# A change to a kernel

A Trainium2 kernel in raw Bass for eight cores. Each change is traced through the code before it is run; then its result is given, and at the end why.

## The inputs

From the reference program:

~~~python
D_MODEL = 1024
BATCH = 8
SEQ = 2048
DEPTH = 2
HEAD_DIM = 64
SWA_Q_HEADS = 8
SWA_KV_HEADS = 2
SWA_WINDOW = 128
MOBA_HEADS = 8
MOBA_BLOCK = 256
MOBA_TOPK = 3
MOBA_Q_CHUNK = 32
D_FF = 4 * D_MODEL
ROPE_THETA = 10000.0
NORM_EPS = 1e-6
NEG_INF = -1e30
SWA_Q_W = SWA_Q_HEADS * HEAD_DIM
SWA_KV_W = SWA_KV_HEADS * HEAD_DIM
MOBA_W = MOBA_HEADS * HEAD_DIM
IN_SPLITS = [SWA_Q_W, SWA_KV_W, SWA_KV_W, MOBA_W, MOBA_W, MOBA_W, D_MODEL, D_MODEL]
IN_W = int(sum(IN_SPLITS))
IN_OFFSETS = [int(o) for o in np.cumsum(IN_SPLITS)[:-1]]
_gather_bh = jax.vmap(jax.vmap(_take_blocks))
def setup_inputs(seed: int = 0) -> dict:
    key = jax.random.key(seed)
    ks = jax.random.split(key, 20)
    f32 = jnp.float32
    def nrm(k, shape, scale):
        return jax.random.normal(k, shape, f32) * scale
    x = jax.random.normal(ks[0], (BATCH, SEQ, D_MODEL), f32)
    c = jax.random.normal(ks[1], (BATCH, D_MODEL), f32)
    offs = jax.random.randint(ks[2], (BATCH, 1), 0, 1024, dtype=jnp.int32)
    positions = (jnp.arange(SEQ, dtype=jnp.int32)[None, :] + offs).astype(jnp.int32)
    return {
        "x": x,
        "c": c,
        "positions": positions,
        "rms_mix": 1.0 + nrm(ks[3], (DEPTH, D_MODEL), 0.05),
        "rms_mlp": 1.0 + nrm(ks[4], (DEPTH, D_MODEL), 0.05),
        "w_ada": nrm(ks[5], (DEPTH, D_MODEL, 6 * D_MODEL), 0.5 * D_MODEL ** -0.5),
        "b_ada": nrm(ks[6], (DEPTH, 6 * D_MODEL), 0.02),
        "w_in": nrm(ks[7], (DEPTH, D_MODEL, IN_W), D_MODEL ** -0.5),
        "q_norm_swa": 1.0 + nrm(ks[8], (DEPTH, HEAD_DIM), 0.05),
        "k_norm_swa": 1.0 + nrm(ks[9], (DEPTH, HEAD_DIM), 0.05),
        "q_norm_moba": 1.0 + nrm(ks[10], (DEPTH, HEAD_DIM), 0.05),
        "k_norm_moba": 1.0 + nrm(ks[11], (DEPTH, HEAD_DIM), 0.05),
        "swa_sinks": nrm(ks[12], (DEPTH, SWA_Q_HEADS), 0.5),
        "w_o_swa": nrm(ks[13], (DEPTH, SWA_Q_W, D_MODEL), SWA_Q_W ** -0.5),
        "w_o_moba": nrm(ks[14], (DEPTH, MOBA_W, D_MODEL), MOBA_W ** -0.5),
        "w_out": nrm(ks[15], (DEPTH, D_MODEL, D_MODEL), D_MODEL ** -0.5),
        "w_up": nrm(ks[16], (DEPTH, D_MODEL, D_FF), D_MODEL ** -0.5),
        "w_down": nrm(ks[17], (DEPTH, D_FF, D_MODEL), D_FF ** -0.5),
    }
~~~

## The kernel

This version passes the check below. Parts that the changes do not touch are left out, as marked.

~~~python
import numpy as np
from contextlib import ExitStack
import concourse.bass as bass
import concourse.mybir as mybir
from concourse.bass_utils import run_bass_kernel_spmd
F32 = mybir.dt.float32
BF16 = mybir.dt.bfloat16
I32 = mybir.dt.int32
AF = mybir.ActivationFunctionType
ALU = mybir.AluOpType
AX = mybir.AxisListType
D = 1024
SEQ = 2048
NT = 16
NS = 4
DFF = 4096
INW = 4352
EPS = 1e-6
# ... lines 19 to 23 left out
class Sched:
    def __init__(self):
        self.ops = []
# ... lines 27 to 30 left out
    def add(self, alts, reads=(), writes=(), dma_key=None, nbytes=0, tab=None):
# ... lines 32 to 59 left out
        self.ops.append(dict(alts=alts, eng=alts[0][0], fn=alts[0][1], dur=alts[0][2], deps=deps,
                             dma_key=dma_key, nbytes=nbytes, signal=False, vt=self.vt, tab=tab, tiles=tiles))
        return idx
    def window(self, first, t0, t1, last=None):
        ops = self.ops[first:last]
        total = sum(o['dur'] for o in ops) or 1.0
        acc = 0.0
        for o in ops:
            o['vt'] = t0 + (t1 - t0) * acc / total
            acc += o['dur']
    def schedule(self):
        ops = self.ops
# ... lines 72 to 106 left out
        SEM = 0.08
# ... lines 108 to 131 left out
        order = []
        for _ in range(n):
# ... lines 134 to 186 left out
            for j in succ[i]:
                left[j] -= 1
                pe_pe = e == 'pe' and ops[j]['eng'] == 'pe' and len(ops[j]['alts']) == 1
                rt = free[e] if pe_pe else done + SEM
# ... lines 191 to 203 left out
        self.ops = new
        self.last_writer = {k: pos[w] for k, w in self.last_writer.items()}
    def emit(self, nc, stack, final_wait_keys=()):
        ops = self.ops
# ... lines 208 to 230 left out
        sems = {e: stack.enter_context(nc.semaphore('s_' + e)) for e in ENGS if cnt[e] > 0}
        dsems = {k: stack.enter_context(nc.semaphore('d_%s' % k)) for k in dcnt}
# ... lines 233 to 236 left out
        for i, op in enumerate(ops):
# ... lines 238 to 250 left out
            for k, (v, d) in sorted(need.items(), key=lambda x: -x[1][1]):
                if kn.get(k, 0) >= v:
                    continue
                waits.append((k, v))
# ... lines 255 to 262 left out
        def run(engname, eng):
            for i in per_eng[engname]:
                op = ops[i]
                for (kind, name), v in op['waits']:
                    eng.wait_ge(dsems[name] if kind == 'd' else sems[name], v)
# ... lines 268 to 289 left out
class Tile:
# ... lines 291 to 294 left out
        self.more = more
        self.line = line
# ... lines 297 to 305 left out
    def view(self, shape, dt=F32, bank=0):
        return View(self, bank * 2048, tuple(shape), dt)
class Arena:
# ... lines 309 to 315 left out
    def view(self, off, shape, dt):
        return View(self, off, tuple(shape), dt)
class View:
    def __init__(self, arena, off, shape, dt, p0=0, p1=128, idx=None, bc=None):
        self.arena, self.off, self.shape, self.dt = arena, off, shape, dt
# ... lines 321 to 323 left out
    def __getitem__(self, key):
        if not isinstance(key, tuple):
            key = (key,)
# ... lines 327 to 352 left out
    def ap(self):
        esz = DSIZE[self.dt]
        n = int(np.prod(self.shape))
        e0 = (self.arena.base + self.off) // esz
        base = self.arena.t[self.dt][self.p0:self.p1, e0:e0 + n]
        if len(self.shape) > 1:
            names = ' '.join('d%d' % i for i in range(len(self.shape)))
            kw = {'d%d' % i: self.shape[i] for i in range(1, len(self.shape))}
            base = base.rearrange('p (%s) -> p %s' % (names, names), **kw)
        return base[(slice(None),) + tuple(self.idx)]
    @property
    def keys(self):
# ... lines 365 to 386 left out
        if self.p1 > 64:
            halves.append(1)
        return [(self.arena.name, gi, h) for gi in grains for h in halves]
class Raw:
    def __init__(self, ap, keys=()):
        self.ap = ap
        self.keys = list(keys)
TABS = {AF.Ln: 'ln', AF.Tanh: 'tanh', AF.Silu: 'silu', AF.Sin: 'sin'}
def _bc(v, where, n):
    a = v.ap
    dims = [list(x) for x in a.ap]
# ... lines 398 to 404 stand in the diff
            cb[m + 32, 128 + m] = -1.0
        else:
# ... lines 407 to 422 stand in the diff
KV = 131072
TR = 172032
SB_BYTES = 212736
def build_program(L=2):
    nc = bass.Bass("TRN2", target_bir_lowering=False)
    x_d = nc.dram_tensor("x", [SEQ, D], F32, kind="ExternalInput").ap()
    out_d = nc.dram_tensor("out", [SEQ, D], F32, kind="ExternalOutput").ap()
    pos_d = nc.dram_tensor("pos", [SEQ], I32, kind="ExternalInput").ap()
# ... lines 431 to 438 stand in the diff
    w_ob_d = nc.dram_tensor("w_o_moba", [L, 512, D], F32, kind="ExternalInput").ap()
# ... lines 440 to 463 stand in the diff
            return sb(XS0 + s * 16384 + 8192, (8, 512), BF16)
# ... lines 465 to 477 stand in the diff
        cin = sb(VB + 2064, (8,), F32)
        esink = sb(VB + 2112, (16,), F32)
        kmean = sb(VB + 2304, (4, 8), F32)
        kmpad = sb(VB + 2432, (4, 64), BF16)
# ... lines 482 to 508 stand in the diff
        rot = {}
        def nxt(name, lst):
            i = rot.get(name, 0)
            rot[name] = i + 1
            return lst[i % len(lst)]
        def fsize(v):
            a = v.ap
            n = 1
            for x in a.ap[1:] if hasattr(a, 'ap') else a.shape[1:]:
                n *= x[1] if hasattr(x, '__len__') else x
            return n
        def mms(items, after=()):
            r, w = list(after), []
            dur = 0.0
            parts = []
            for n_, (out, lhsT, rhs, start, stop) in enumerate(items):
                r += list(lhsT.keys) + list(rhs.keys)
                if not start:
                    r += list(out.keys)
                w += list(out.keys)
                nfree = fsize(rhs)
                dur += max(nfree / 2400.0, 0.05) + 0.004 if n_ == 0 else 0.03
                parts.append((out, lhsT, rhs, start, stop))
            def fn(e, parts=parts):
                ins = None
                for o, l_, rr, a, b in parts:
                    ins = e.matmul(o.ap, l_.ap, rr.ap, start=a, stop=b)
                return ins
            S.add([('pe', fn, dur)], r, w)
# ... lines 538 to 545 stand in the diff
            if eng == 'dve':
                return 0.155 + n / 960.0 / fast
            return 0.25 + n * (0.0022 if two else 0.00155)
        def act(out, in_, func, bias=None, scale=1.0):
            r = list(in_.keys)
            kw = {'scale': scale}
            d = cost('act', fsize(in_))
            if bias is not None:
                r += list(bias.keys)
                kw['bias'] = bias.ap
                d += 0.09
            S.add([('act', lambda e, o=out, i=in_: e.activation(out=o.ap, in_=i.ap, func=func, **kw), d)],
                  r, out.keys, tab=TABS.get(func))
        def tt(out, in0, in1, op, engs=('dve',), fast=1):
            def fn(e, o=out, a=in0, b=in1):
                return e.tensor_tensor(out=o.ap, in0=a.ap, in1=b.ap, op=op)
            n = fsize(out)
            S.add([(g, fn, cost(g, n, True, fast)) for g in engs], list(in0.keys) + list(in1.keys), out.keys)
        def ts(out, in0, s1, s2, op0, op1=None, engs=('dve',), fast=1):
            r = list(in0.keys)
            a1, a2 = s1, s2
            if isinstance(s1, (View, Raw)):
                r += list(s1.keys)
                a1 = s1.ap
            if isinstance(s2, (View, Raw)):
                r += list(s2.keys)
                a2 = s2.ap
            def fn(e, o=out, a=in0):
                if op1 is None:
                    return e.tensor_scalar(out=o.ap, in0=a.ap, scalar1=a1, scalar2=None, op0=op0)
                return e.tensor_scalar(out=o.ap, in0=a.ap, scalar1=a1, scalar2=a2, op0=op0, op1=op1)
            S.add([(g, fn, cost(g, fsize(out), False, fast)) for g in engs], r, out.keys)
        def stt(out, in0, sc, in1, op0, op1):
            r = list(in0.keys) + list(in1.keys)
            a = sc
            if isinstance(sc, (View, Raw)):
                r += list(sc.keys)
                a = sc.ap
            S.add([('dve', lambda e, o=out, x=in0, y=in1: e.scalar_tensor_tensor(
                out=o.ap, in0=x.ap, scalar=a, in1=y.ap, op0=op0, op1=op1), cost('dve', fsize(out)) + 0.05)], r, out.keys)
        def cp(out, in_, engs=('dve',), fast=1):
            alts = []
            n = fsize(out)
            for g in engs:
                if g == 'act':
                    alts.append((g, lambda e, o=out, i=in_: e.copy(out=o.ap, in_=i.ap), cost(g, n)))
                else:
                    alts.append((g, lambda e, o=out, i=in_: e.tensor_copy(out=o.ap, in_=i.ap), cost(g, n, False, fast)))
            S.add(alts, in_.keys, out.keys)
# ... lines 595 to 600 left out
        def dma(out, in_, eng='sp', key=None, after=()):
            n = 128 * 4 * fsize(out if isinstance(out, View) else in_)
            if key is None:
                dmac[eng] += 1
                key = '%s%d' % (eng, dmac[eng] % 28)
            S.add([(eng, lambda e, o=out.ap, i=in_.ap: e.dma_start(out=o, in_=i), 0.45 if eng == 'sp' else 1.0)],
                  list(in_.keys) + list(after), out.keys, dma_key=key, nbytes=n)
        def wdma(dst, src2d):
            dma(dst, Raw(src2d.rearrange("(kc p) c -> p kc c", p=128)), 'pool')
        ALL = [(b,) for b in range(8)]
        pool_banks = [ALL]
# ... lines 612 to 623 stand in the diff
            cp(esk[g * 64:(g + 1) * 64], SBV.view(esink.off, (L, 2, 4), F32)[g * 64:(g + 1) * 64, :, g])
        memset(kmpad, 0.0)
        def modv(l):
            return vec(l, 272, 48)
        def A1(l):
            return vec(l, 464, 8)
        def A2(l):
            return vec(l, 496, 8)
        def GAIN(l, i):
            return vec(l, 64 + i, 1) if False else sb(VB + l * 1024 + (64 + i) * 4, (1,), F32)
        def ada_group(l, g, wA):
            c0 = g * 2
            dma(wA, Raw(w_ada_d[l, :, c0 * 128:(c0 + 2) * 128].rearrange("(kc p) c -> p kc c", p=128)), 'pool')
            pm = ps((2,), more=True, line='ada')
            for j in range(2):
                for k in range(8):
                    mm(pm[:, j:j + 1], wA[:, k, j * 128:(j + 1) * 128], silc[:, k:k + 1], k == 0, k == 7)
            tt(modv(l)[:, c0:c0 + 2], pm, vec(l, 16, 48) if False else sb(VB + l * 1024 + (16 + c0) * 4, (2,), F32),
               ALU.add)
        def ada_fin(l, part):
            mv = modv(l)
            if part == 0:
# ... lines 646 to 652 stand in the diff
                     qa=sb(RW + 16384, (8, 512), BF16), qb=sb(RW + 24576, (8, 512), BF16), kva=wkva)
            wdma(w['kva'], w_in_d[l, :, 512:768])
            wdma(w['kb'], w_in_d[l, :, 1280:1792])
            wdma(w['vb'], w_in_d[l, :, 1792:2304])
            return w
        def load_wq(l, w, t):
            at(t)
            nat = sb(KV + 32768, (8, 512), BF16)
            wdma(nat, w_in_d[l, :, 0:512])
            n5 = sb(KV + 32768, (8, 2, 4, 64), BF16)
            q5 = sb(RW + 16384, (8, 4, 2, 64), BF16)
# ... lines 664 to 691 stand in the diff
            TWO_PI = float(2 * np.pi)
            cp(x, posi[:, s])
            ts(x, x, invf, None, ALU.mult)
            ts(C, x, 1.0 / TWO_PI, None, ALU.mult)
            cp(Ci, C)
            cp(C, Ci)
            stt(A_, C, -C1, x, ALU.mult, ALU.add)
            stt(A_, C, -C2, A_, ALU.mult, ALU.add)
            ts(C, A_, float(np.pi), None, ALU.is_gt)
            stt(A_, C, -TWO_PI, A_, ALU.mult, ALU.add)
# ... lines 702 to 706 left out
            return cs
        def keep_table(s, cs, after=()):
            dma(Raw(cs_d[s], ['cs%d' % s]), cs.arena.view(cs.off, (1024,), F32), 'sp', after=after)
        at(-96.0)
        load_pos(0)
        for t in range(4):
            at(-90.0 + t)
            load_x(t)
        at(-95.0)
# ... lines 716 to 722 stand in the diff
        for k in range(8):
            for j in range(16):
                mm(pm0[:, j:j + 1], first[k][:, j * 128:(j + 1) * 128], silc[:, k:k + 1], k == 0 and j == 0, k == 7 and j == 15)
        tt(modv(0)[:, 0:16], pm0, sb(VB + 16 * 4, (16,), F32), ALU.add)
        ada_fin(0, 0)
# ... lines 728 to 730 left out
        tabs += [rope_table(s) for s in range(2, 4)]
        gates = [first[5].keys, W1['kb'].keys, W1['vb'].keys]
        for t in range(4, NT):
            at(-60.0 + t)
            load_x(t, gates[t // 4 - 1])
        load_wq(0, W1, 4.0)
# ... lines 737 to 795 stand in the diff
            pin = ps((512,), more=True, line='qk')
            for k in range(8):
                mm(pin, wcols(k), h[:, k], k == 0, k == 7)
            act(sq_, pin, AF.Square)
            pm = ps((512,))
            mm(pm, Bones, sq_, True, True)
            act(r_, pm, AF.Ln, bias=epsc)
            act(r_, r_, AF.Exp, scale=-0.5)
            stt(xn_, pin, gain, r_, ALU.mult, ALU.mult)
            pr = ps((512,))
            mm(pr, Rt, xn_, True, True)
# ... lines 807 to 819 stand in the diff
            tsl = slice(tq * 128, (tq + 1) * 128)
            pva = ps((128,), more=True, line='v')
            for k in range(8):
                mm(pva, h[:, k, tsl], w['kva'][:, k, 128:256], k == 0, k == 7)
            cp(vst[:, c, 0:128], pva, engs=('act', 'dve'))
            pvb = ps((512,), more=True, line='v')
            for k in range(8):
# ... lines 827 to 834 stand in the diff
                v_block(s, p, w)
                qk_item(lambda k, p=p: w['kb'][:, k, p * 128:(p + 1) * 128], s, GAIN(l, 3), kbT[:, p, sl], cs)
            for b in range(2 * s, 2 * s + 2):
                if b > 6:
                    continue
                reduce(kmean[:, :, b:b + 1], kbT[:, :, b * 256:(b + 1) * 256])
                for p in range(4):
                    for hf in range(2):
                        h = 2 * p + hf
# ... lines 844 to 850 stand in the diff
            for p in range(4):
                qk_item(lambda k, p=p: w['qb'][:, k, p * 128:(p + 1) * 128], s, GAIN(l, 2), A[:, 4 + p], cs)
        def gate_bias(s):
            A = ATs(s)
            bt = biasT[s % 2]
            for tq in range(4):
                qsl = slice(tq * 128, (tq + 1) * 128)
                nb = (s * 4 + tq) // 2
                pgt = tile(SC1, line='sc')
                pg = pgt.view((64,))
# ... lines 861 to 873 left out
                pt = ps((128,), BF16, SC1, line='sc')
# ... lines 875 to 879 left out
        def att_stage(l, s):
# ... lines 881 to 888 left out
            for tq in range(4):
# ... lines 890 to 893 left out
                pn, pd = tn.view((512,)), td.view((512,))
                for ci, c in enumerate(chunks):
                    ts_ = tile(SC2, line='sc')
                    sc = ts_.view((2, 4, 128))
# ... lines 898 to 905 left out
                dn = nxt('den', den)
# ... lines 907 to 911 left out
            for p in range(4):
                nch = 4 * s + 4
                pn, pd = ps((512,), F32, [(4,)], line='num'), ps((512,), F32, [(5,)], line='den')
                for j in range(nch):
                    cl = j - 4 * s
                    q0 = max(cl, 0) * 128
                    sc = ps((2, 512), F32, SC2, line='sc')
# ... lines 919 to 936 left out
                dn = nxt('den', den)
# ... lines 938 to 956 left out
        def c_mix(s, w, mx):
            A, h = ATs(s), hTs(s)
            for j in range(8):
                q, jc = j // 4, (j % 4) * 128
                for gi, (wo, a0) in enumerate((('oa', 0), ('ob', 4))):
                    p1 = ps((512,), more=True, line='c')
                    for k in range(8):
                        mm(p1, w['g'][gi * 2 + q][:, k, jc:jc + 128], h[:, k], k == 0, k == 7)
                    act(ctmp[gi], p1, AF.Tanh, scale=0.5)
                    p3 = ps((512,), line='c')
                    for k in range(4):
# ... lines 968 to 985 stand in the diff
            up = [sb(bo + q * 8192, (8, 512), BF16) for q in range(2)]
            dn = [sb(bo + 16384 + q * 8192, (8, 512), BF16) for q in range(2)]
            for q in range(2):
                wdma(up[q], w_up_d[l, :, g * 1024 + q * 512:g * 1024 + (q + 1) * 512])
            for q in range(2):
                wdma(dn[q], w_dn_d[l, g * 1024:(g + 1) * 1024, q * 512:(q + 1) * 512])
            return up, dn
        def h2(s):
            return sb(KV + s * 8192, (8, 512), BF16)
        def mlp_up(s, up, u):
            for f in range(8):
# ... lines 997 to 1046 stand in the diff
            for s in range(NS):
# ... lines 1048 to 1053 stand in the diff
            c_t = [(165, 240), (240, 320), (320, 400), (400, 428)]
            def c_window(fn, t0, t1, *args):
                i0 = len(S.ops)
                fn(*args)
                S.window(i0, T + t0, T + t1)
            for s in range(NS):
                i0 = len(S.ops)
                att_stage(l, s)
                S.window(i0, T + at_t[s][0], T + at_t[s][1])
                if s > 0:
# ... lines 1064 to 1079 stand in the diff
                if g < 3:
                    MN = load_mlp(l, g + 1, T - 40.0)
                elif l + 1 < L:
                    W1 = load_w1(l + 1, T - 40.0)
                    load_wq(l + 1, W1, T - 40.0)
                for s in range(NS):
                    i0 = len(S.ops)
                    u = ubuf[un % 2]
                    un += 1
# ... lines 1089 to 1112 stand in the diff
                    MW = MN
        S.schedule()
        S.emit(nc, st, final_wait_keys=outkeys)
    nc._plan = S
# ... lines 1117 to 1122 left out
def _in_maps(x, c, positions, rms_mix, rms_mlp, b_ada, q_norm_swa, k_norm_swa, q_norm_moba, k_norm_moba,
             swa_sinks, weights):
    cb, cf = _host_consts()
    L = 2
    vecs = np.zeros((128, L * 68), np.float32)
    pidx = np.arange(128) % 64
    for l in range(L):
        o = l * 68
        vecs[:, o + 0:o + 8] = rms_mix[l].reshape(8, 128).T
        vecs[:, o + 8:o + 16] = rms_mlp[l].reshape(8, 128).T
        vecs[:, o + 16:o + 64] = b_ada[l].reshape(48, 128).T
        vecs[:, o + 64] = q_norm_swa[l][pidx]
        vecs[:, o + 65] = k_norm_swa[l][pidx]
        vecs[:, o + 66] = q_norm_moba[l][pidx]
        vecs[:, o + 67] = k_norm_moba[l][pidx]
    maps = []
# ... lines 1139 to 1145 stand in the diff
def kernel(x, c, positions, rms_mix, rms_mlp, w_ada, b_ada, w_in, q_norm_swa, k_norm_swa,
           q_norm_moba, k_norm_moba, swa_sinks, w_o_swa, w_o_moba, w_out, w_up, w_down):
    f = lambda a: np.ascontiguousarray(np.asarray(a, dtype=np.float32))
    x = f(x)
    weights = dict(w_ada=f(w_ada), w_in=f(w_in), w_o_swa=f(w_o_swa), w_o_moba=f(w_o_moba),
                   w_out=f(w_out), w_up=f(w_up), w_down=f(w_down))
    args = (f(c), np.asarray(positions), f(rms_mix), f(rms_mlp), f(b_ada), f(q_norm_swa), f(k_norm_swa),
            f(q_norm_moba), f(k_norm_moba), f(swa_sinks), weights)
    n = x.shape[0]
# ... lines 1155 to 1157 left out
~~~

## The check

Each version is built for the chip and then run in the instruction-level simulator with its race detector on. The run must end, and the outputs must be finite and agree with the reference within bounds. A version can fail by a data race, a semaphore race, a deadlock, NaN or inf, wrong values, a read of memory that it has not written, or a refusal by the build. The simulator fills memory that was never written with NaN and refuses most reads of bytes that still belong to an earlier tile.

## Change 1, to the kernel above

~~~diff
--- before.py
+++ after.py
@@ -398,7 +398,7 @@
     dims.insert(where, [0, n])
     return Raw(bass.AP(a.tensor, a.offset, dims), v.keys)
 def _host_consts():
-    cb = np.zeros((128, 768), np.float32)
+    cb = np.zeros((128, 640), np.float32)
     cb[:, 0:128] = np.eye(128, dtype=np.float32)
     for m in range(128):
         if m % 64 < 32:
@@ -407,16 +407,14 @@
             cb[m - 32, 128 + m] = 1.0
     cb[0:64, 256:320] = 1.0 / 64
     cb[64:128, 320:384] = 1.0 / 64
-    cb[:, 384:512] = 1.0 / 1024
     kk = np.arange(128)[:, None]
     qq = np.arange(128)[None, :]
-    cb[:, 512:640] = np.where(kk <= qq, 1.0, 0.0)
-    cb[:, 640:768] = np.where(kk > qq, 1.0, 0.0)
-    cf = np.zeros((128, 136), np.float32)
-    cf[:, 0:128] = np.eye(128, dtype=np.float32)
+    cb[:, 384:512] = np.where(kk <= qq, 1.0, 0.0)
+    cb[:, 512:640] = np.where(kk > qq, 1.0, 0.0)
+    cf = np.zeros((128, 8), np.float32)
     p = np.arange(128)
-    cf[:, 128] = (10000.0 ** (-((p % 32).astype(np.float32)) / 32.0)).astype(np.float32)
-    cf[:, 129] = EPS
+    cf[:, 0] = (10000.0 ** (-((p % 32).astype(np.float32)) / 32.0)).astype(np.float32)
+    cf[:, 1] = EPS
     return cb, cf
 XS0 = 0
 RW = 65536
@@ -431,8 +429,9 @@
     cT_d = nc.dram_tensor("cT", [128, 8], F32, kind="ExternalInput").ap()
     vec_d = nc.dram_tensor("vecs", [128, L * 68], F32, kind="ExternalInput").ap()
     sink_d = nc.dram_tensor("sinks", [L, 8], F32, kind="ExternalInput").ap()
-    cb_d = nc.dram_tensor("cb", [128, 768], F32, kind="ExternalInput").ap()
-    cf_d = nc.dram_tensor("cf", [128, 136], F32, kind="ExternalInput").ap()
+    cb_d = nc.dram_tensor("cb", [128, 640], F32, kind="ExternalInput").ap()
+    cf_d = nc.dram_tensor("cf", [128, 8], F32, kind="ExternalInput").ap()
+    b_ada_d = nc.dram_tensor("b_ada", [L, 6 * D], F32, kind="ExternalInput").ap()
     w_ada_d = nc.dram_tensor("w_ada", [L, D, 6 * D], F32, kind="ExternalInput").ap()
     w_in_d = nc.dram_tensor("w_in", [L, D, INW], F32, kind="ExternalInput").ap()
     w_oa_d = nc.dram_tensor("w_o_swa", [L, 512, D], F32, kind="ExternalInput").ap()
@@ -440,24 +439,24 @@
     w_out_d = nc.dram_tensor("w_out", [L, D, D], F32, kind="ExternalInput").ap()
     w_up_d = nc.dram_tensor("w_up", [L, D, DFF], F32, kind="ExternalInput").ap()
     w_dn_d = nc.dram_tensor("w_down", [L, DFF, D], F32, kind="ExternalInput").ap()
-    xsp_d = [[nc.dram_tensor("xsp%d_%d" % (l, s), [128, 8, 512], F32, kind="Internal").ap() for s in range(NS)]
-             for l in range(L)]
+    xsp_d = [nc.dram_tensor("xsp%d" % s, [128, 4, D], F32, kind="Internal").ap() for s in range(NS)]
     cs_d = [nc.dram_tensor("cs%d" % s, [128, 1024], F32, kind="Internal").ap() for s in range(NS)]
     S = Sched()
     with ExitStack() as st:
+        T0 = TR + 5376
         sbt = st.enter_context(nc.sbuf_tensor("SB", [128, SB_BYTES // 2], BF16))
         SBA = Arena('SB', sbt, 256)
         SBV = Arena('SBV', sbt, 8)
         PSA = Arena('PS', st.enter_context(nc.psum_tensor("PS", [128, 4096], F32)), 2048)
         def sb(off, shape, dt):
-            return (SBV if TR <= off < TR + 6144 else SBA).view(off, shape, dt)
+            return (SBV if TR <= off < T0 else SBA).view(off, shape, dt)
         lines = {}
         def tile(allow=None, more=False, line=None):
             return Tile(PSA, allow or pool_banks[0], more, lines.setdefault(line, [1]) if line else None)
         def ps(shape, dt=F32, allow=None, more=False, line=None):
             return tile(allow, more, line).view(shape, dt)
         def xslot(s):
-            return sb(XS0 + s * 16384, (8, 512), F32)
+            return sb(XS0 + s * 16384, (4, 1024), F32)
         def ATs(s):
             return sb(XS0 + s * 16384, (8, 512), BF16)
         def hTs(s):
@@ -465,13 +464,11 @@
         identb = sb(TR, (128,), BF16)
         Rt = sb(TR + 256, (128,), BF16)
         Bones = sb(TR + 512, (128,), BF16)
-        Oones = sb(TR + 768, (128,), BF16)
-        mL = sb(TR + 1024, (128,), BF16)
-        mU = sb(TR + 1280, (128,), BF16)
-        identf = sb(TR + 1536, (128,), F32)
-        invf = sb(TR + 2048, (1,), F32)
-        epsc = sb(TR + 2052, (1,), F32)
-        VB = TR + 2304
+        mL = sb(TR + 768, (128,), BF16)
+        mU = sb(TR + 1024, (128,), BF16)
+        invf = sb(TR + 1280, (1,), F32)
+        epsc = sb(TR + 1284, (1,), F32)
+        VB = TR + 1312
         def vec(l, off, n):
             return sb(VB + l * 1024 + off, (n,), F32)
         silc = sb(VB + 2048, (8,), BF16)
@@ -482,27 +479,29 @@
         gsb = sb(VB + 2944, (8, 8), F32)
         biasq = sb(VB + 3200, (2, 8, 8), BF16)
         rkf = sb(VB + 3456, (56,), F32)
-        T0 = TR + 6144
+        ones64 = sb(VB + 3680, (64,), BF16)
+        sums = [sb(VB + 3808 + i * 32, (4,), F32) for i in range(3)]
+        roots = [sb(VB + 3808 + i * 32 + 16, (4,), F32) for i in range(3)]
         Pb = [sb(T0 + i * 2048, (2, 512), BF16) for i in range(4)]
-        nm_r, nm_t = sb(T0 + 30464, (512,), F32), sb(T0 + 32512, (512,), F32)
-        nrm_rs = [sb(T0 + o, (512,), F32) for o in (0, 8192, 10240)]
-        nrm_t = [sb(T0 + 2048 + i * 2048, (512,), F32) for i in range(2)]
-        sqs = [sb(T0 + 6144 + i * 2048, (512,), F32) for i in range(3)]
+        xnb = [sb(T0 + 8192 + i * 2048, (1024,), BF16) for i in range(4)]
         den = [sb(T0 + 8192 + i * 2048, (512,), F32) for i in range(2)]
         biasT = [sb(T0 + 12288 + i * 1024, (512,), BF16) for i in range(2)]
-        ones64 = sb(T0 + 14336, (64,), BF16)
         esk = sb(VB + 2176, (L, 4), F32)
-        cmpo = T0 + 16384
-        mixs = [sb(T0 + 18176, (8, 512), BF16), sb(T0, (8, 512), BF16)]
-        ctmp = [sb(T0 + 26368 + i * 2048, (512,), F32) for i in range(2)]
-        wkva = sb(T0 + 30464, (8, 256), BF16)
-        ubuf = [sb(T0 + 12288 + i * 8192, (8, 512), BF16) for i in range(2)]
+        cmpo = T0 + 14336
+        mixs = [sb(T0 + 18432, (8, 512), BF16), sb(T0, (8, 512), BF16)]
+        ctmp = [sb(T0 + 26624 + i * 2048, (512,), F32) for i in range(2)]
+        gt1 = sb(T0 + 30720, (1024,), F32)
+        gt2 = sb(T0 + 26624, (1024,), F32)
+        wkva = sb(T0 + 30720, (8, 256), BF16)
+        ubuf = mixs
+        ytmp = [[sb(T0 + 16384, (512,), F32)], [sb(T0 + o, (512,), F32) for o in (16384, 30720, 32768)],
+                [sb(T0 + 8192 + i * 2048, (512,), F32) for i in range(4)]]
         qkset = []
         for i in range(4):
             o = RW + 32768 + i * 6144
             qkset.append((sb(o, (512,), BF16), sb(o + 1024, (512,), BF16), sb(o + 2048, (512,), F32),
                           sb(o + 4096, (512,), F32)))
-        csb = [sb(RW + 57344 + i * 4096, (2, 512), F32) for i in range(2)]
+        csb = [sb((RW + 57344 if i < 2 else T0 + 18432) + i % 2 * 4096, (2, 512), F32) for i in range(4)]
         kaT = sb(KV + 16384, (SEQ,), BF16)
         kbT = sb(KV, (4, SEQ), BF16)
         vst = sb(KV + 20480, (16, 640), BF16)
@@ -538,8 +537,8 @@
         def mm(out, lhsT, rhs, start, stop):
             mms([(out, lhsT, rhs, start, stop)])
         def tr(out, in_, ident):
-            S.add([('pe', lambda e, o=out, i=in_, d=ident: e.transpose(o.ap, i.ap, d.ap),
-                    0.235 if in_.dt == F32 else 0.1)], list(in_.keys) + list(ident.keys), out.keys)
+            S.add([('pe', lambda e, o=out, i=in_, d=ident: e.transpose(o.ap, i.ap, d.ap), 0.064)],
+                  list(in_.keys) + list(ident.keys), out.keys)
         def cost(eng, n, two=False, fast=1):
             if eng == 'act':
                 return 0.175 + n * 0.000833
@@ -612,12 +611,12 @@
         def at(t):
             S.vt = t
         at(-100.0)
-        dma(sb(TR + 1536, (136,), F32), Raw(cf_d), 'sp')
+        dma(sb(TR + 1280, (8,), F32), Raw(cf_d), 'sp')
         dma(cin, Raw(cT_d), 'sp')
         for l in range(L):
             dma(vec(l, 0, 68), Raw(vec_d[:, l * 68:(l + 1) * 68]), 'sp')
         dma(esink, Raw(sink_d.rearrange("l h -> (l h)").partition_broadcast(128)), 'sp')
-        dma(sb(TR, (768,), BF16), Raw(cb_d), 'pool')
+        dma(sb(TR, (640,), BF16), Raw(cb_d), 'pool')
         act(silc, cin, AF.Silu)
         act(esink, esink, AF.Exp)
         for g in range(2):
@@ -646,7 +645,20 @@
                 stt(A1(l), mv[:, 8:16], 1.0, sb(VB + l * 1024, (8,), F32), ALU.add, ALU.mult)
             else:
                 stt(A2(l), mv[:, 32:40], 1.0, sb(VB + l * 1024 + 32, (8,), F32), ALU.add, ALU.mult)
-                ts(mv[:, 16:24], mv[:, 16:24], 0.5, None, ALU.mult)
+        def ada_gate(l, c0, gt, bufs, half):
+            dma(gt, Raw(b_ada_d[l, c0:c0 + 1024].partition_broadcast(128)), 'sp')
+            for q in range(4):
+                wA = bufs[q % len(bufs)]
+                cols = slice(c0 + q * 256, c0 + (q + 1) * 256)
+                dma(wA, Raw(w_ada_d[l, :, cols].rearrange("(kc p) c -> p kc c", p=128)), 'pool')
+                pm = ps((256,), more=True, line='ada')
+                for k in range(8):
+                    sc = silc[:, k:k + 1]
+                    mm(pm, Raw(sc.ap.to_broadcast([128, 128]), sc.keys), wA[:, k], k == 0, k == 7)
+                g = gt[:, q * 256:(q + 1) * 256]
+                tt(g, pm, g, ALU.add)
+                if half:
+                    ts(g, g, 0.5, None, ALU.mult, engs=('dve', 'pool'), fast=2)
         def load_w1(l, t):
             at(t)
             w = dict(kb=sb(RW, (8, 512), BF16), vb=sb(RW + 8192, (8, 512), BF16),
@@ -664,28 +676,20 @@
             for g in range(2):
                 cp(q5[:, :, :, g], n5[:, :, g], engs=('dve', 'pool'), fast=4)
             wdma(w['qb'], w_in_d[l, :, 768:1280])
-        adab = [sb(T0 + 18176 + i * 4096, (8, 256), BF16) for i in range(3)]
-        xin = [sb((XS0 + 3 * 16384 if i < 4 else RW) + i * 4096, (8, 128), F32) for i in range(8)]
+        adab = [sb(T0 + i * 4096, (8, 256), BF16) for i in range(2)]
         def load_x(t, after=()):
-            xi = xin[t % 8]
-            dma(xi, Raw(x_d[t * 128:(t + 1) * 128, :].rearrange("p (a b) -> p a b", b=128)), 'sp', after=after)
             s, tq = t // 4, t % 4
-            xs = xslot(s)
-            for hb in range(2):
-                pv = ps((4, 128))
-                for kk in range(4):
-                    tr(pv[:, kk], xi[:, hb * 4 + kk], identf)
-                cp(xs[:, hb * 4:hb * 4 + 4, tq * 128:(tq + 1) * 128], pv, engs=('act', 'dve'))
-        posi = sb(XS0 + 2 * 16384, (4, 512), I32)
+            dma(xslot(s)[:, tq], Raw(x_d[t * 128:(t + 1) * 128, :]), 'sp', after=after)
+        posi = sb(RW + 16384, (4, 512), I32)
         def load_pos(h):
             n = slice(h * 1024, (h + 1) * 1024)
             dma(posi[:, 2 * h:2 * h + 2], Raw(pos_d[n].partition_broadcast(128).rearrange("p (a b) -> p a b", b=512)),
                 'sp')
         def rope_table(s):
-            P0 = KV + 32768 if s % 2 == 0 else XS0 + 2 * 16384 + 8192
+            P0 = KV + 32768 if s % 2 == 0 else RW + 24576
             x = sb(P0, (512,), F32)
             C, Ci = sb(P0 + 2048, (512,), F32), sb(P0 + 4096, (512,), I32)
-            cs = csb[s] if s < 2 else sb(T0 + 18176 + (s - 2) * 4096, (2, 512), F32)
+            cs = csb[s]
             B_, A_ = cs[:, 0], cs[:, 1]
             C1 = 6.28125
             C2 = float(2 * np.pi - 6.28125)
@@ -716,7 +720,7 @@
         tabs = [rope_table(s) for s in range(2)]
         at(-80.0)
         first = [sb(RW + 32768 + i * 4096, (2048,), BF16) for i in range(6)] + [
-            sb(T0 + 12288, (2048,), BF16), sb(T0 + 18176, (2048,), BF16)]
+            sb(T0 + i * 4096, (2048,), BF16) for i in range(2)]
         for k in range(8):
             dma(first[k], Raw(w_ada_d[0, k * 128:(k + 1) * 128, 0:2048]), 'pool')
         pm0 = ps((16,))
@@ -737,59 +741,41 @@
         at(30.0)
         for s in range(NS):
             keep_table(s, tabs[s], xslot(3).keys)
-        def spill(l, s):
-            dma(Raw(xsp_d[l][s], ['xsp%d_%d_%d' % (l, s, j) for j in range(8)]), xslot(s), 'sp')
-        def norm(s, acol, bcol, dest, order):
+        def spill(s):
+            dma(Raw(xsp_d[s], ['xsp%d_%d' % (s, h) for h in range(2)]), xslot(s), 'sp')
+        def norm(s, acol, bcol, dest):
             xs = xslot(s)
-            nrm_r = nm_r
-            pm = ps((512,), more=True, line='norm')
-            for n_, k in enumerate(order):
-                def f_act(e, o=dest[:, k].ap, i=xs[:, k].ap):
-                    return e.activation(out=o, in_=i, func=AF.Square)
-                def f_tt(e, o=dest[:, k].ap, i=xs[:, k].ap):
-                    return e.tensor_tensor(out=o, in0=i, in1=i, op=ALU.mult)
-                S.add([('act', f_act, cost('act', 512)), ('pool', f_tt, cost('pool', 512, True))],
-                      xs[:, k].keys, dest[:, k].keys)
-            for n_, k in enumerate(order):
-                mms([(pm, Oones, dest[:, k], n_ == 0, n_ == 7)], dest.keys if n_ == 0 else ())
-            act(nrm_r, pm, AF.Ln, bias=epsc)
-            act(nrm_r, nrm_r, AF.Exp, scale=-0.5)
-            for k in order:
-                t_ = nm_t
-                stt(t_, xs[:, k], acol[:, k:k + 1], nrm_r, ALU.mult, ALU.mult)
-                o, b = dest[:, k], bcol[:, k:k + 1]
-                def f_id(e, o=o.ap, i=t_.ap, b=b.ap):
-                    return e.activation(out=o, in_=i, func=AF.Identity, bias=b)
-                def f_ts(e, o=o.ap, i=t_.ap, b=b.ap):
-                    return e.tensor_scalar(out=o, in0=i, scalar1=b, scalar2=None, op0=ALU.add)
-                S.add([('act', f_id, cost('act', 512) + 0.09), ('pool', f_ts, cost('pool', 512))],
-                      list(t_.keys) + list(b.keys), o.keys)
-        def norm_in_place(s, acol, bcol):
-            xs, dest = xslot(s), hTs(s)
-            nrm_r = nxt('nr', nrm_rs)
-            pm = ps((512,))
-            for k in range(8):
-                q = nxt('sqt', sqtmp2)
-                def f_act(e, o=q.ap, i=xs[:, k].ap):
-                    return e.activation(out=o, in_=i, func=AF.Square)
-                def f_tt(e, o=q.ap, i=xs[:, k].ap):
-                    return e.tensor_tensor(out=o, in0=i, in1=i, op=ALU.mult)
-                S.add([('act', f_act, cost('act', 512)), ('pool', f_tt, cost('pool', 512, True))],
-                      xs[:, k].keys, q.keys)
-                mm(pm, Oones, q, k == 0, k == 7)
-            act(nrm_r, pm, AF.Ln, bias=epsc)
-            act(nrm_r, nrm_r, AF.Exp, scale=-0.5)
-            for k in range(7, -1, -1):
-                t_ = nxt('nt', nrm_t)
-                stt(t_, xs[:, k], acol[:, k:k + 1], nrm_r, ALU.mult, ALU.mult)
-                o, b = dest[:, k], bcol[:, k:k + 1]
-                def f_id(e, o=o.ap, i=t_.ap, b=b.ap):
-                    return e.activation(out=o, in_=i, func=AF.Identity, bias=b)
-                def f_ts(e, o=o.ap, i=t_.ap, b=b.ap):
-                    return e.tensor_scalar(out=o, in0=i, scalar1=b, scalar2=None, op0=ALU.add)
-                S.add([('act', f_id, cost('act', 512) + 0.09), ('pool', f_ts, cost('pool', 512))],
-                      list(t_.keys) + list(b.keys), o.keys)
-        sqtmp2 = [sb(T0 + o, (512,), BF16) for o in (6144, 7168, 12288, 13312)]
+            sm, rt = nxt('sum', sums), nxt('root', roots)
+            for tq in range(4):
+                j, q = xnb[tq], sm[:, tq:tq + 1]
+                S.add([('act', lambda e, o=j.ap, i=xs[:, tq].ap, a=q.ap: e.activation(
+                    out=o, in_=i, func=AF.Square, accum_out=a), cost('act', 1024) + 0.1)],
+                    xs[:, tq].keys, list(j.keys) + list(q.keys))
+            act(rt, sm, AF.Ln, bias=epsc, scale=1.0 / 1024)
+            act(rt, rt, AF.Exp, scale=-0.5)
+            for tq in range(4):
+                o, i, r = xnb[tq], xs[:, tq], rt[:, tq:tq + 1]
+                def f_id(e, o=o.ap, i=i.ap, r=r.ap):
+                    return e.activation(out=o, in_=i, func=AF.Identity, scale=r)
+                def f_ts(e, o=o.ap, i=i.ap, r=r.ap):
+                    return e.tensor_scalar(out=o, in0=i, scalar1=r, scalar2=None, op0=ALU.mult)
+                S.add([('act', f_id, cost('act', 1024)), ('pool', f_ts, cost('pool', 1024)),
+                       ('dve', f_ts, cost('dve', 1024, False, 2))], list(i.keys) + list(r.keys), o.keys)
+            for k2 in range(4):
+                pt = ps((2, 512), BF16)
+                for k in range(2):
+                    kb = k2 * 2 + k
+                    for tq in range(4):
+                        tr(pt[:, k, tq * 128:(tq + 1) * 128], xnb[tq][:, kb * 128:(kb + 1) * 128], identb)
+                for k in range(2):
+                    kb = k2 * 2 + k
+                    o, i, a, b = dest[:, kb], pt[:, k], acol[:, kb:kb + 1], bcol[:, kb:kb + 1]
+                    def f_id(e, o=o, i=i, a=a, b=b):
+                        return e.activation(out=o.ap, in_=i.ap, func=AF.Identity, scale=a.ap, bias=b.ap)
+                    def f_ts(e, o=o, i=i, a=a, b=b):
+                        return e.tensor_scalar(out=o.ap, in0=i.ap, scalar1=a.ap, scalar2=b.ap, op0=ALU.mult, op1=ALU.add)
+                    S.add([('act', f_id, cost('act', 512) + 0.09), ('dve', f_ts, cost('dve', 512))],
+                          list(i.keys) + list(a.keys) + list(b.keys), o.keys)
         def qk_item(wcols, s, gain, dest, cs):
             h = hTs(s)
             sq_, xn_, r_, t_ = nxt('qk', qkset)
@@ -807,13 +793,9 @@
             tt(t_, xn_, cs[:, 0], ALU.mult, engs=('dve', 'pool'))
             tt(r_, pr, cs[:, 1], ALU.mult)
             tt(dest, t_, r_, ALU.add, engs=('dve', 'pool'))
-        kept = tabs + tabs[:2]
         def load_cs(s):
-            c = csb[s % 2]
-            if kept:
-                return kept.pop(0)
+            c = csb[s]
             dma(c.arena.view(c.off, (1024,), F32), Raw(cs_d[s], ['cs%d' % s]), 'sp')
-            return c
         def v_block(s, tq, w):
             h = hTs(s)
             c = s * 4 + tq
@@ -827,8 +809,10 @@
                 mm(pvb, h[:, k, tsl], w['vb'][:, k], k == 0, k == 7)
             cp(vst[:, c, 128:640], pvb, engs=('act', 'dve'))
         def kv_stage(l, s, w):
-            cs = load_cs(s)
-            norm_in_place(s, A1(l), modv(l)[:, 0:8])
+            cs = csb[s]
+            if l > 0:
+                load_cs(s)
+            norm(s, A1(l), modv(l)[:, 0:8], hTs(s))
             sl = slice(s * 512, (s + 1) * 512)
             qk_item(lambda k: w['kva'][:, k, 0:128], s, GAIN(l, 1), kaT[:, sl], cs)
             for p in range(4):
@@ -844,7 +828,7 @@
                         ts(kmpad[hf * 64:(hf + 1) * 64, p, h * 8 + b:h * 8 + b + 1],
                            kmean[hf * 64:(hf + 1) * 64, p, b:b + 1], 1.0 / 256, None, ALU.mult)
         def q_stage(l, s, w):
-            cs = load_cs(s)
+            cs = csb[s]
             A = ATs(s)
             for p in range(4):
                 qk_item(lambda k, p=p: w['qa'][:, k, p * 128:(p + 1) * 128], s, GAIN(l, 0), A[:, p], cs)
@@ -968,18 +952,26 @@
                         mm(p3, w[wo][:, k, j * 128:(j + 1) * 128], A[:, a0 + k], k == 0, k == 3)
                     stt(ctmp[gi], ctmp[gi], 1.0, p3, ALU.add, ALU.mult)
                 tt(mx[:, j], ctmp[0], ctmp[1], ALU.add, engs=('dve', 'pool'))
-        def c_out(l, s, w, mx):
+        def gated_sum(s, tq, hf, pd, gt, tmps):
+            js = slice(hf * 512, (hf + 1) * 512)
+            y, x = nxt('y%d' % len(tmps), tmps), xslot(s)[:, tq, js]
+            tt(y, pd, gt[:, js], ALU.mult)
+            tt(x, x, y, ALU.add, engs=('dve', 'pool'))
+        def c_out(l, s, w, mx, tmps):
             xs = xslot(s)
-            for h_ in range(2):
-                js = slice(h_ * 4, h_ * 4 + 4)
-                dma(xs[:, js], Raw(xsp_d[l][s][:, js], ['xsp%d_%d_%d' % (l, s, j) for j in range(h_ * 4, h_ * 4 + 4)]),
-                    'sp')
-            for j in range(8):
-                q, jc = j // 4, (j % 4) * 128
-                p5 = ps((512,), line='c')
-                for k in range(8):
-                    mm(p5, w['out'][q][:, k, jc:jc + 128], mx[:, k], k == 0, k == 7)
-                stt(xs[:, j], p5, modv(l)[:, 16 + j:17 + j], xs[:, j], ALU.mult, ALU.add)
+            for h in range(2):
+                tqs = slice(h * 2, h * 2 + 2)
+                if l == 0:
+                    src = Raw(x_d[s * 512 + h * 256:s * 512 + (h + 1) * 256].rearrange("(t p) c -> p t c", p=128))
+                else:
+                    src = Raw(xsp_d[s][:, tqs], ['xsp%d_%d' % (s, h)])
+                dma(xs[:, tqs], src, 'sp')
+            for tq in range(4):
+                for hf in range(2):
+                    p5 = ps((512,), line='c')
+                    for k in range(8):
+                        mm(p5, mx[:, k, tq * 128:(tq + 1) * 128], w['out'][hf][:, k], k == 0, k == 7)
+                    gated_sum(s, tq, hf, p5, gt1, tmps)
         def load_mlp(l, g, t):
             at(t)
             bo = RW + (g % 2) * 32768
@@ -997,50 +989,34 @@
                 pu = ps((512,), line='mlp')
                 for k in range(8):
                     mm(pu, up[f // 4][:, k, (f % 4) * 128:(f % 4 + 1) * 128], h2(s)[:, k], k == 0, k == 7)
-                sq = nxt('sq', sqs)
-                act(sq, pu, AF.Square)
-                stt(u[:, f], pu, 0.0, sq, ALU.is_gt, ALU.mult)
-        def mlp_down(l, s, dn, u):
-            xs = xslot(s)
-            for j in range(8):
-                pd = ps((512,), line='mlp')
-                for f in range(8):
-                    mm(pd, dn[j // 4][:, f, (j % 4) * 128:(j % 4 + 1) * 128], u[:, f], f == 0, f == 7)
-                stt(xs[:, j], pd, modv(l)[:, 40 + j:41 + j], xs[:, j], ALU.mult, ALU.add)
-        ostage = [sb(RW + i * 16384, (4, 8, 128), F32) for i in range(2)]
+                act(u[:, f], pu, AF.Square)
+                stt(u[:, f], pu, 0.0, u[:, f], ALU.is_gt, ALU.mult)
+        outkeys = []
+        def mlp_down(l, s, dn, u, tmps, last):
+            for tq in range(4):
+                t = s * 4 + tq
+                for hf in range(2):
+                    pd = ps((512,), line='mlp')
+                    for f in range(8):
+                        mm(pd, u[:, f, tq * 128:(tq + 1) * 128], dn[hf][:, f], f == 0, f == 7)
+                    gated_sum(s, tq, hf, pd, gt2, tmps)
+                    if last:
+                        js = slice(hf * 512, (hf + 1) * 512)
+                        key = 'out%d_%d' % (t, hf)
+                        outkeys.append(key)
+                        dma(Raw(out_d[t * 128:(t + 1) * 128, js], [key]), xslot(s)[:, tq, js], 'sp',
+                            key='xo%d' % (t % 4))
         adam = [sb(KV + 32768 + i * 4096, (8, 256), BF16) for i in range(2)]
-        outkeys = []
-        def store_out(s):
-            xo = ostage[s % 2]
-            xs = xslot(s)
-            step = 8 if s < 3 else 2
-            for j in range(8):
-                pv = ps((4, 128))
-                for tq in range(4):
-                    tr(pv[:, tq], xs[:, j, tq * 128:(tq + 1) * 128], identf)
-                cp(xo[:, :, j], pv, engs=('act', 'dve'))
-                if (j + 1) % step == 0:
-                    j0 = j + 1 - step
-                    key = 'out%d_%d' % (s, j0)
-                    for tq in range(4):
-                        t = s * 4 + tq
-                        outkeys.append('%s_%d' % (key, tq))
-                        dma(Raw(out_d[t * 128:(t + 1) * 128, j0 * 128:(j + 1) * 128].rearrange(
-                            "p (a b) -> p a b", b=128), ['%s_%d' % (key, tq)]), xo[:, tq, j0:j + 1], 'sp',
-                            key='xo%d' % (tq % 4))
         T = 0.0
         for l in range(L):
-            if l == 0:
-                for s in range(NS):
-                    spill(0, s)
             for s in range(NS):
                 i0 = len(S.ops)
                 kv_stage(l, s, W1)
                 S.window(i0, T + s * 17.0, T + s * 17.0 + 20.0)
                 if l == 0:
                     i0 = len(S.ops)
-                    for g in range(8 + 4 * s, 12 + 4 * s):
-                        ada_group(0, g, adab[g % 3 if s == 3 else 2])
+                    for g in range(12 + 2 * s, 14 + 2 * s):
+                        ada_group(0, g, adab[g % 2])
                     if s == 3:
                         ada_fin(0, 1)
                     S.window(i0, T + s * 17.0, T + s * 17.0 + 17.0)
@@ -1048,6 +1024,10 @@
                 i0 = len(S.ops)
                 q_stage(l, s, W1)
                 S.window(i0, T + 68.0 + 18.0 * s, T + 86.0 + 18.0 * s)
+                if s == 2:
+                    i0 = len(S.ops)
+                    ada_gate(l, 2048, gt1, [sb(T0 + 8192 + i * 4096, (8, 256), BF16) for i in range(2)], True)
+                    S.window(i0, T + 100.0, T + 136.0)
             pool_banks[0] = [(6,), (7,)]
             WC = load_c(l, T + 60.0)
             at_t = [(138, 160), (160, 240), (240, 320), (320, 400)]
@@ -1064,16 +1044,17 @@
                     t0, t1 = c_t[s - 1]
                     c_window(c_mix, t0, t0 * 0.3 + t1 * 0.7, s - 1, WC, mixs[0])
                     if s < 3:
-                        c_window(c_out, t0 * 0.3 + t1 * 0.7, t1, l, s - 1, WC, mixs[0])
+                        c_window(c_out, t0 * 0.3 + t1 * 0.7, t1, l, s - 1, WC, mixs[0], ytmp[0])
             pool_banks[0] = ALL
             c_window(c_mix, 400, 428, 3, WC, mixs[1])
-            c_window(c_out, 428, 442, l, 2, WC, mixs[0])
-            c_window(c_out, 442, 456, l, 3, WC, mixs[1])
+            c_window(c_out, 428, 442, l, 2, WC, mixs[0], ytmp[0])
+            c_window(c_out, 442, 456, l, 3, WC, mixs[1], ytmp[0])
+            c_window(ada_gate, 430, 456, l, 5120, gt2, adam, False)
             T += 456.0
             MW = load_mlp(l, 0, T - 60.0)
             for s in range(NS):
                 i0 = len(S.ops)
-                norm(s, A2(l), modv(l)[:, 24:32], h2(s), range(8))
+                norm(s, A2(l), modv(l)[:, 24:32], h2(s))
                 S.window(i0, T - 56.0 + 28.0 * s, T - 36.0 + 28.0 * s)
             un = 0
             for g in range(4):
@@ -1089,24 +1070,23 @@
                     mlp_up(s, MW[0], u)
                     S.window(i0, T, T + 14.0)
                     i0 = len(S.ops)
-                    mlp_down(l, s, MW[1], u)
+                    mlp_down(l, s, MW[1], u, ytmp[min(g, 1) + 1], g == 3 and l == L - 1)
                     S.window(i0, T + 14.0, T + 28.0)
                     if l + 1 < L:
                         i0 = len(S.ops)
                         m = g * 4 + s
-                        for n_ in range(24 * m // 12, min(24, 24 * (m + 1) // 12)):
-                            ada_group(l + 1, n_, adam[n_ % 2])
-                            if n_ == 7:
-                                ada_fin(l + 1, 0)
-                            if n_ == 23:
-                                ada_fin(l + 1, 1)
+                        cols = list(range(8)) + list(range(12, 20))
+                        n_ = cols[m]
+                        ada_group(l + 1, n_, adam[m % 2])
+                        if n_ == 7:
+                            ada_fin(l + 1, 0)
+                        if n_ == 19:
+                            ada_fin(l + 1, 1)
                         S.window(i0, T, T + 28.0)
                     if g == 3:
                         i0 = len(S.ops)
                         if l + 1 < L:
-                            spill(l + 1, s)
-                        else:
-                            store_out(s)
+                            spill(s)
                         S.window(i0, T + 28.0, T + 45.0)
                     T += 28.0
                 if g < 3:
@@ -1139,7 +1119,7 @@
     for b in range(x.shape[0]):
         m = dict(x=np.ascontiguousarray(x[b]), pos=np.ascontiguousarray(positions[b]).astype(np.int32),
                  cT=np.ascontiguousarray(c[b].reshape(8, 128).T), vecs=vecs,
-                 sinks=np.ascontiguousarray(swa_sinks), cb=cb, cf=cf)
+                 sinks=np.ascontiguousarray(swa_sinks), b_ada=np.ascontiguousarray(b_ada), cb=cb, cf=cf)
         m.update(weights)
         maps.append(m)
     return maps
~~~

### Trace

1. Hunks in order.
- `_host_consts`: `cb` 768→640 (`Oones` dropped), `cf` 136→8; new input `b_ada`; `xsp_d` per slot only.
- `T0 = TR + 5376`; `xslot` becomes token-major (4, 1024); constants, `VB`, `ones64` move; new `sums`, `roots`, `xnb`, `gt1`, `gt2`, `ytmp`; `ubuf = mixs`; four `csb`.
- `tr` cost; constant DMAs resized.
- `ada_gate` new: broadcast gate rows via a broadcast `lhsT`.
- `adab`, `first[6:8]`, `posi`, odd `P0` move; `load_x` is a plain DMA.
- One `norm`: Square with `accum_out`, bf16 transposes into PSUM, scale and bias on evacuation.
- `load_cs`, `kv_stage`, `q_stage` use `csb[s]`.
- `gated_sum`, `c_out`, `mlp_down` token-major; `mlp_up` squares into `u[:, f]` instead of `sq`; output stored from `xslot`.
- Main loop: layer-0 spill removed, ada group indices changed, `ada_gate` calls added.

2. Constant region. With offsets from `TR`: `cb` fills 0..1280, `cf` 1280..1312, `VB` = 1312. `rkf` ends at VB+3680, `ones64` at VB+3808, `roots[2]` at VB+3904 = TR+5216, below `T0` at 5376. `invf`, `epsc` at 1280, 1284 match `cf[:, 0]`, `cf[:, 1]`; `mL`, `mU` at bytes 768, 1024 match columns 384, 512.

3. Top of SBUF. `T0` = 172032+5376 = 177408, a multiple of 256. The highest views (`gt1`, `wkva`, `ytmp[1][2]`) end at T0+34816 = 212224, under `SB_BYTES` 212736.

4. Prologue. `posi` (RW+16384, 8192 B) and odd `P0` (RW+24576..30720) overlay `qa` and `qb`. These are written by `load_wq(0, W1, 4.0)`, traced after the last `rope_table`, so the key tracking sees write-after-read. `load_w1` DMAs `kb`, `vb` into RW+0..16384, clear of `posi`. `csb[2]`, `csb[3]` sit at T0+18432 and T0+22528; `first[6]`, `first[7]` at T0+0..8192 no longer touch them.

5. `csb` lifetime. During kv and q stages the T0 writers are `adab` (0..8192), `xnb` and gate buffers (8192..16384), `gt1` (30720). None reaches 18432..26624. `qkset` ends at RW+57344, where `csb[0]` starts. For layer 1, `ubuf[0]` has overwritten `csb[2:4]`, and `if l > 0: load_cs(s)` reloads each before its first read. `load_c` is left out; it is traced after all q stages.

6. `gt1` over `wkva`. Both start at T0+30720. `kva` is last read in `kv_stage(l, 3)`; `ada_gate` writes `gt1` at q stage s == 2. `gt1` is last read by `c_out(l, 3)`. `load_w1(l + 1)` refills `wkva` at g == 3. Could the MLP temporaries clobber it? `ytmp[min(g, 1) + 1]` gives `ytmp[1]` (30720, 32768) only for g = 0; g = 1..3 use 8192..16384. Closed by that index.

7. `gt2` over `ctmp`. `gt2` is T0+26624..30720, written after `c_mix(3)`, the last `ctmp` user. In the MLP `ubuf[0]` ends at exactly 26624, `ubuf[1]` is 0..8192. `ytmp[0]` at 16384..18432 shares bytes with `cmpo` = 14336, which has 4096 B before `mixs[0]`; in the passing layout it had 18176−16384 = 1792 B, so it ends at 16128 and the two stay apart.

8. `adam` at KV+32768..40960 ends at `TR`. It overlaps `vst` (KV+20480..40960), dead after `att_stage(l, 3)`, which precedes the `gt2` call. In the MLP at g == 3, `load_wq(l + 1)` fills `nat` there and copies it to `q5` before the later `ada_group` writes in trace order; those get write-after-read edges.

9. Ada columns. Layer 0: `pm0` gives modv 0:16; g = 12..13, …, 18..19 gives 24:40. Layer 1: m = 0..7 gives 0:16, m = 8..15 gives n_ 12..19. Reads are 0:8, 8:16, 24:32, 32:40, all written. Chunks 16:24 and 40:48 are now unwritten; their printed readers (`16 + j`, `40 + j`, the 0.5 scaling) are removed. Gate columns 16·128 = 2048 and 40·128 = 5120 match the calls, and `half` carries the 0.5 for `gt1` only.

10. `ada_gate` matmul. `lhsT` is `silc[:, k]` repeated over 128 columns, so out[m, n] = Σ silc·w, the same on all partitions, 256 fp32 in one bank, `start` at k == 0. The Trainium skill (TensorE: Matmul & The Clock Gate) lists a weight column step range of −1023 to 1024 for fast weight load, which includes 0. Whether the builder takes a step-0 stationary operand is not printed. `tt(g, pm, g, ALU.add)` has one PSUM input on DVE; the pool alternative touches SBUF only.

11. `norm` statistics. `accum_out` writes `sm[:, tq]`, listed in the write keys, so the following Ln depends on it. ln(sum/1024 + eps) then exp(−0.5·) is the inverse RMS per token, now per partition. Whether the accumulator starts from zero per instruction the Trainium skill does not say; the call passes no accumulate option. `rt` as pointer scale is in the read keys. The `emit` lines that turn same-engine edges into waits are left out.

12. Aliasing in `kv_stage`. `dest = hTs(s)` is the upper 8192 B of `xslot(s)`, tokens tq 2, 3. All four reads of `xs[:, tq]` are traced before the first `dest[:, kb]` write, which also waits through all four `xnb`. No spill of layer 0 is needed: `c_out` reloads from `x_d` with `(t p) c -> p t c`, token s·512+h·256+t·128+p, as `load_x` does. For layer 1 `spill(s)` precedes the overwrite, with keys `xsp%d_%d` matching the reload.

13. Transposes. `pt` is 2×512 bf16 = 2048 B, one bank; each output is 128 bf16 at a 256 B boundary. By the Trainium skill (PSUM — Partial Sum Buffer), such transposes overwrite, clear only bits, and aligned even runs land in place. The two evacuations of one bank may be placed on ACT and DVE: that page makes two readers of one bank a collision. Both carry the same 2048 B grain key; the code that serialises PSUM readers is left out, so no fault is shown. Neither alternative is pool.

14. Output matmuls. `mx[:, k, tq…]` is [features, tokens] as `lhsT`, `w['out'][hf][:, k]` is [features, 512 columns]; `dn[hf][:, f]` likewise. `gt[:, js]` matches hf. In `mlp_up`, ACT writes `u[:, f]` from `pu`, then DVE reads `pu` and `u[:, f]`; that read-after-write also keeps them apart on the bank. The mask is 0 or 1, so bf16 rounding equals the old one.

15. Stores. `key='xo%d' % (t % 4)` is shared by hf = 0, 1 and all s: 8 DMAs per semaphore. The Trainium skill (DMA: Bandwidth & Descriptors) warns that two in flight on one semaphore can satisfy a partial wait early. After these stores nothing writes `xslot` (last group, last layer), so, apart from any chaining in `add`, the only waiters are the final waits on `outkeys`. Would the wait for the hf = 0 value be ambiguous? That depends on whether `add` chains DMAs of one key, which is left out; the rotating `% 28` keys need that same chaining.

16. Weighing. Every moved buffer has a writer before its first read and no overlap is live. The riskiest new access is `ytmp[1]`/`gt1` over `wkva`, closed by `ytmp[min(g, 1) + 1]`. Open on unprinted code: the broadcast `lhsT`, accumulator start, PSUM reader ordering, store semaphores. No printed line shows a fault, so the forecast is a pass.

Verdict before the run: it passes the check (chance of passing: 66 in 100).

### Result

The version failed with a data race.

~~~text
PsumBankConflict: PSUM bank conflict (core 0): DVE READ(PS) and the earlier Activation READ(PS) both use PSUM bank 1, partitions 0-31, and nothing orders them: the earlier instruction is Activation instruction #18 and engine DVE is only synchronized with Activation instructions through #12.
Prior Instruction I-13611 : ACT Activation out=[dt.bfloat16@SB_set+4608:[[106368, 128], [1, 512]]] in=[dt.bfloat16@PS_set+1536:[[8192, 128], [1, 512]], dt.float32@SB_set+43405:[[53184, 128], [1, 1]], dt.float32@SB_set+43453:[[53184, 128], [1, 1]], 0] func=ActivationFunctionType.Identity  update:S[s_act]++1
Current Instruction I-16604 : DVE TensorScalarPtr out=[dt.bfloat16@SB_set+4096:[[106368, 128], [1, 512]]] in=[dt.bfloat16@PS_set+1024:[[8192, 128], [1, 512]], dt.float32@SB_set+43452:[[53184, 128], [1, 1]], dt.float32@SB_set+43404:[[53184, 128], [1, 1]]] op0=AluOpType.mult reverse0=False op1=AluOpType.add reverse1=False apply_transpose=False is_tensor_scalar_addr=False is_scalar_tensor_tensor=False is_tensor_tensor_scan=False negate_second_output=False  update:S[s_dve]++1
~~~

## Trying a fix

The DVE `TensorScalarPtr` reads `PS_set+1024` and the earlier ACT `Activation` reads `PS_set+1536`, both bf16: bytes 2048 and 3072, the two halves of bank 1. Their outputs at `SB_set+4096` and `SB_set+4608` are `dest[:, 0]` and `dest[:, 1]` of `hTs(0)`. In `norm`, `pt = ps((2, 512), BF16)` fills one bank, and each half gets its own `S.add` with an ACT and a DVE alternative. Both depend on the transposes, but read after read gives no edge, so DVE knows ACT only through #12 while the other read is #18. Step 13 raised this collision and left it open. A repair must keep one bank from two unordered readers. A separate tile per half does that and keeps both engine choices. The other printed double readers, `qk_item` and `mlp_up`, are ordered by data.

~~~diff
--- before.py
+++ after.py
@@ -763,12 +763,12 @@
                        ('dve', f_ts, cost('dve', 1024, False, 2))], list(i.keys) + list(r.keys), o.keys)
             for k2 in range(4):
-                pt = ps((2, 512), BF16)
+                pt = [ps((512,), BF16) for _ in range(2)]
                 for k in range(2):
                     kb = k2 * 2 + k
                     for tq in range(4):
-                        tr(pt[:, k, tq * 128:(tq + 1) * 128], xnb[tq][:, kb * 128:(kb + 1) * 128], identb)
+                        tr(pt[k][:, tq * 128:(tq + 1) * 128], xnb[tq][:, kb * 128:(kb + 1) * 128], identb)
                 for k in range(2):
                     kb = k2 * 2 + k
-                    o, i, a, b = dest[:, kb], pt[:, k], acol[:, kb:kb + 1], bcol[:, kb:kb + 1]
+                    o, i, a, b = dest[:, kb], pt[k], acol[:, kb:kb + 1], bcol[:, kb:kb + 1]
                     def f_id(e, o=o, i=i, a=a, b=b):
                         return e.activation(out=o.ap, in_=i.ap, func=AF.Identity, scale=a.ap, bias=b.ap)
~~~

Each tile now takes four transposes and has exactly one reader, so ACT and DVE work on different banks, and reuse of a bank passes through a tracked write. `norm` asks for eight tiles instead of four, but neither evacuation needs the other tile, so no circular wait for banks is seen. The run stopped in the first `norm`; a later fault, such as the `xo` semaphores shared by stores, may still be hidden. A pass is the likelier outcome. Chance of passing: 80 in 100.

The patched version passed the check.

The pass confirms that one bank per half removes the unordered pair, and no second fault showed; the patched version was not run on a chip. It cures the fault and keeps both engine choices. It gives up the packing of two blocks in one bank: eight tiles per `norm` instead of four. "read after read gives no edge" rests on the left-out body of `add`, though the message bears it out.

## Why change 1 failed

The rule comes from the Trainium skill (PSUM — Partial Sum Buffer): two engines must not use one bank and quadrant at once, reads and disjoint columns included. A chip would be harmed: that page reports status 1004 and wrong read data when such accesses overlap. Before the change, `cp(xs[…], pv, engs=('act', 'dve'))` in `load_x` was the sole reader of `pv`, so either engine was safe.

The trace in hindsight. Step 13 reached the pair and the rule, then dropped them: "Both carry the same 2048 B grain key; the code that serialises PSUM readers is left out, so no fault is shown." The body of `add` is indeed left out, but the step assumed that such code exists. A shared key in two read lists is no write-to-read edge, and the printed call passes `pt` as a read only.

A comparison with the printed passing code was available: the PSUM tiles whose readers are printed there have one reader, or a second reader chained by data to the first, the very link that step 14 used for `pu`. `pt` had two independent readers open to two engines. Step 16 should have ranked it above "`ytmp[1]`/`gt1` over `wkva`", and its "No printed line shows a fault" passed over two printed reads of one bank with no printed link between them. Of its open points, the broadcast `lhsT` did build, and the patched version passed with it and with the accumulator and the store semaphores unchanged.

Step 7 contradicts itself: it says that `ytmp[0]` "shares bytes with `cmpo`" and then that "the two stay apart". By its own count `cmpo` ends by 16128, provided that the passing layout kept it clear of `mixs[0]`, and `ytmp[0]` starts at 16384, so the first phrase is false.

To carry over. When a change packs two results into one PSUM bank and lets ScalarE or VectorE evacuate each part, look for a printed dependency between the two readers. It may be direct or run through other instructions. A shared read key is not one; without a dependency, count the pair as a bank conflict wherever the two can land on different engines and touch the same 32-partition quadrant.
